# A change to a kernel

A Trainium2 kernel in Tile. Each change is traced through the code before it is run; then its result is given, and at the end why.

## The inputs

From the reference program:

~~~python
D_MODEL = 1024
BATCH = 1
SEQ = 512
DEPTH = 2
GRID_W = 64
CTX_LEN = 256
N_HEADS = 8
QK_NOPE = 64
QK_ROPE = 32
V_DIM = 64
Q_LORA = 256
KV_LORA = 128
ROPE_BASE = 10000.0
Q_BLOCK = 128
SGU_DIM = 256
SGU_HEADS = 4
CHUNK = 128
POOL_DIM = 256
POOL_WINDOWS = (2, 4, 8, 16)
N_POOL = len(POOL_WINDOWS)
POOL_GDIM = POOL_DIM // N_POOL
FOURIER_DIM = 256
FOURIER_HEADS = 4
ATTN_DIM = N_HEADS * V_DIM
MIX_DIM = ATTN_DIM + SGU_DIM + POOL_DIM + FOURIER_DIM
OFF_Q = 0
OFF_KV = OFF_Q + Q_LORA
OFF_KR = OFF_KV + KV_LORA
OFF_SGU = OFF_KR + QK_ROPE
OFF_POOL = OFF_SGU + 2 * SGU_DIM
OFF_FOURIER = OFF_POOL + POOL_DIM
IN_DIM = OFF_FOURIER + FOURIER_DIM
D_FF = ((8 * D_MODEL + 3 * 256 - 1) // (3 * 256)) * 256
LN_EPS = 1e-6
DEEPNORM_ALPHA = (2.0 * DEPTH) ** 0.25
DEEPNORM_BETA = (8.0 * DEPTH) ** -0.25
kernel_name = 'hybrid_parallel_mixer_dit'
~~~

The reference program's inputs, by name, type and shape:

~~~text
x: float32 [1, 512, 1024]
c: float32 [1, 1024]
ctx: float32 [1, 256, 1024]
c_ctx: float32 [1024]
w_mod: float32 [2, 1024, 6144]
b_mod: float32 [2, 6144]
w_in: float32 [2, 1024, 1440]
q_norm: float32 [2, 256]
w_uq: float32 [2, 256, 768]
kv_norm: float32 [2, 128]
w_uk: float32 [2, 128, 512]
w_uv: float32 [2, 128, 512]
sgu_ln_g: float32 [2, 256]
sgu_ln_b: float32 [2, 256]
w_spatial: float32 [2, 4, 128, 128]
b_spatial: float32 [2, 4, 128]
w_pool: float32 [2, 4, 64, 64]
pool_scale: float32 [2, 256]
w_fourier: float32 [2, 256, 256]
w_out: float32 [2, 1280, 1024]
ln1_g: float32 [2, 1024]
ln1_b: float32 [2, 1024]
w_ffn1: float32 [2, 1024, 2816]
w_ffn3: float32 [2, 1024, 2816]
w_ffn2: float32 [2, 2816, 1024]
ln2_g: float32 [2, 1024]
ln2_b: float32 [2, 1024]
~~~

## The kernel

This version passes the check below. Parts that the changes do not touch are left out, as marked.

~~~python
import math
from contextlib import ExitStack
import numpy as np
import concourse.bass as bass
import concourse.tile as tile
from concourse import mybir
from concourse.masks import make_identity
from concourse._compat import with_exitstack
F32 = mybir.dt.float32
F32R = mybir.dt.float32r
AF = mybir.ActivationFunctionType
ALU = mybir.AluOpType
AX = mybir.AxisListType.X
P = 128
D = 1024
KD = D // P
LX, LC = 512, 256
NTX, NTC = LX // P, LC // P
NT = NTX + NTC
LJ = LX + LC
NH = 8
DFF = 2816
NF = DFF // P
ALPHA = 4.0 ** 0.25
EPS = 1e-6
QSCALE = 96.0 ** -0.5
POOLW = (2, 4, 8, 16)
OA, OB, OD, OC = 0, 416, 928, 1184
NA, NB_, ND, NC_ = 416, 512, 256, 256
NAT = 448
UW = 1032
KO = (4, 5, 6, 7, 8, 9, 0, 1, 2, 3)
WW = 1032
PC, PX, PL = 8, 280, 800
FX, FC = LX // 2 + 2, LC // 2 + 2
def host_tables():
# ... lines 37 to 42 left out
    sgn = np.tile(np.repeat([-1.0, 1.0], 8), 2)
# ... lines 44 to 54 left out
    def dft(L):
        n = L // 2 + 2
        tt = np.arange(L)[:, None]
        k = np.arange(n)[None]
        a = 2 * np.pi * ((tt * k) % L) / L
        c, s = np.cos(a), np.sin(a)
        s[(2 * tt * k) % L == 0] = 0.0
        c[:, L // 2 + 1:] = 0.0
        s[:, L // 2:] = 0.0
        return np.stack([c, s], 1) / math.sqrt(L * 64.0)
    cnt = np.zeros((P, 2, 5, 8))
    e = np.arange(8)
    for gi, w in enumerate(POOLW):
# ... lines 68 to 80 left out
def hybrid_kernel(ctx: ExitStack, tc: tile.TileContext, out: bass.AP, g: dict):
    nc = tc.nc
    cp = ctx.enter_context(tc.tile_pool(name="cp", bufs=1))
    stp = ctx.enter_context(tc.tile_pool(name="stp", bufs=8))
    yp = ctx.enter_context(tc.tile_pool(name="yp", bufs=5))
    sp = ctx.enter_context(tc.tile_pool(name="sp", bufs=4))
    wp = ctx.enter_context(tc.tile_pool(name="wp", bufs=5))
    up = ctx.enter_context(tc.tile_pool(name="up", bufs=22))
    rvp = ctx.enter_context(tc.tile_pool(name="rvp", bufs=3))
    ps2 = ctx.enter_context(tc.tile_pool(name="ps2", bufs=2, space=bass.MemoryType.PSUM))
    ps1 = ctx.enter_context(tc.tile_pool(name="ps1", bufs=4, space=bass.MemoryType.PSUM))
    drp = ctx.enter_context(tc.tile_pool(name="drp", bufs=1, space=bass.MemoryType.DRAM))
    cnt = [0]
    def nm(s):
        cnt[0] += 1
        return f"{s}_{cnt[0]}"
    def U(dt=F32, n=UW):
        return up.tile([P, UW], dt, tag="U", name=nm("u"))[:, :n]
    def Y(n=512):
        return yp.tile([P, 512], F32, tag="Y", name=nm("y"))[:, :n]
    def ST(n):
        return stp.tile([P, 16], F32, tag="st", name=nm("st"))[:, :n]
    def BC():
        return U(n=D)
    def S4(n=UW):
        return sp.tile([P, UW], F32, tag="S4", name=nm("s4"))[:, :n]
    def W8():
        return wp.tile([P, 2, WW], F32R, tag="W8", name=nm("w8"))
    def PS():
        return ps1.tile([P, 512], F32, tag="S", name=nm("ps"))
    def PD():
        return ps2.tile([P, 2, 512], F32, tag="D", name=nm("pd"))
    scoped = [None]
    kT, ckvT = [], []
    def phase(kind):
        if scoped[0] is not None:
            scoped[0].__exit__(None, None, None)
            scoped[0] = None
        if kind is None:
            return
        scoped[0] = tc.tile_pool(name=nm(kind), bufs={"inp": 10, "att": 1, "ffn": 14}[kind], reuse_waits="tile")
        sc[0] = scoped[0].__enter__()
        if kind == "att":
            kT[:] = [sc[0].tile([P, 2, LJ], F32R, name=nm("kT")) for _ in range(3)]
            ckvT[:] = [sc[0].tile([P, 2, LJ], F32R, name=nm("ckvT"))]
    sc = [None]
    def I(dt=F32, n=UW):
        return sc[0].tile([P, UW], dt, tag="I", name=nm("i"))[:, :n]
    def FT(dt=F32, n=D):
        return sc[0].tile([P, UW], dt, tag="F", name=nm("f"))[:, :n]
    def E(dt=F32):
        return sc[0].tile([P, LJ], dt, tag="E", name=nm("e"), bufs=6)
    f = lambda ap: ap.bitcast(F32)
    A_ = nc.scalar
    V_ = nc.vector
    G_ = nc.gpsimd
    T_ = nc.tensor
    def split(hi, lo, src, eng=None):
        A_.copy(out=hi, in_=src)
        (eng or V_).tensor_tensor(out=lo, in0=src, in1=f(hi), op=ALU.subtract)
    def mm3(ps, lh, ll, rh, rl, start, stop):
        T_.matmul(ps, lhsT=ll, rhs=rh, start=start, stop=False)
        T_.matmul(ps, lhsT=lh, rhs=rl, start=False, stop=False)
        T_.matmul(ps, lhsT=lh, rhs=rh, start=False, stop=stop)
    WOFF = 100
    def wload(src, shape, gate=None):
        n = int(np.prod(shape))
        st = S4(n)
# ... lines 149 to 158 left out
    ident = cp.tile([P, P], F32, name="ident")
    make_identity(nc, ident)
    mhalf = cp.tile([P, 8], F32, name="mhalf")
    V_.memset(mhalf, -0.5)
    rq = cp.tile([P, LX], F32, name="rq")
    rk = cp.tile([P, 2, NTX, 32], F32, name="rk")
    cb = cp.tile([P, 2, P], F32, name="cb")
    ic = cp.tile([P, 2, 5, 8], F32, name="ic")
    modT = cp.tile([P, 2, 4, 2, KD], F32, name="modT")
    PV = cp.tile([P, 2, 41], F32, name="PV")
    sst = cp.tile([P, KD, 32], F32, name="sst")
    gd = drp.tile([2, 2, 2, D], F32, name="gd")
    xn = drp.tile([LX, D], F32, name="xn")
    xc = drp.tile([LC, D], F32, name="xc")
    rd = [[drp.tile([P, D], F32, name=f"rd{l}_{i}") for i in range(NT)] for l in range(2)]
    yd = [[drp.tile([P, LJ], F32, name=f"yd{l}_{i}") for i in range(NF)] for l in range(2)]
    bte = [cp.tile([P, 256], F32, name=f"bte{i}") for i in range(2)]
# ... lines 176 to 182 left out
    def params(l):
        pr = Y(P)
        r = 0
        for n, k in (("q_norm", 2), ("kv_norm", 1), ("ln1_g", 8), ("ln1_b", 8), ("ln2_g", 8), ("ln2_b", 8),
                     ("pool_scale", 2)):
            nc.sync.dma_start(out=pr[r:r + k], in_=g[n][l:l + 1, :].rearrange("o (k p) -> (o k) p", p=P))
            r += k
        nc.sync.dma_start(out=pr[r:r + 4], in_=g["b_spatial"][l])
        yield
        p = PS()
        T_.transpose(p[:, :41], pr[:41], ident[:41, :41])
        V_.tensor_copy(PV[:, l], p[:, :41])
    pv = lambda l, o, k: PV[:, l, o + k:o + k + 1]
    PQ, PKV, PG1, PB1, PG2, PB2, PPS, PBS = 0, 2, 3, 11, 19, 27, 35, 37
    def mods(l, types, c0, n, early=False, run_ahead=False, src_=None):
# ... lines 198 to 205 left out
        if early:
            for k in range(KD):
                w = U(n=4 * n)
                nc.sync.dma_start(out=w.rearrange("p (t c) -> p t c", t=2),
                                  in_=src[k, :, types[0]:types[0] + 2, c0:c0 + 2 * n])
                we.append([w[:, :2 * n], w[:, 2 * n:]])
            yield
        def wk(k):
            if early:
                return we[k]
            ws = []
            for ty in types:
                w = (src_ or S4)(n=2 * n)
                nc.sync.dma_start(out=w, in_=src[k, :, ty, c0:c0 + 2 * n])
                ws.append(w)
            return ws
        ps = None
# ... lines 223 to 225 left out
        ps = PS()
        for k in range(KD):
            ws = nx
            if not run_ahead:
                ws = wk(k) if k else nx
            for j in range(4):
                T_.matmul(ps[32 * j:32 * j + 32, :n], lhsT=sst[:, k, :], rhs=ws[j // 2][:, (j % 2) * n:(j % 2 + 1) * n],
                          start=(k == 0), stop=(k == KD - 1), tile_position=(0, 32 * j))
            if run_ahead and k < KD - 1:
                nx = wk(k + 1)
            yield
        m = Y(n)
        V_.tensor_tensor(out=m, in0=ps[:, :n], in1=bt, op=ALU.add)
        pt = None
        ni = n // P
        for i, ty in enumerate(types):
# ... lines 242 to 246 left out
            slot = {0: 0, 1: 1, 3: 2, 4: 3}[ty]
            if pt is None:
                pt = PS()
                for q in range(ni):
# ... lines 251 to 258 left out
    def run(gen):
        for _ in gen:
            pass
    filler = []
    def fill(n=1):
        while n and filler:
            try:
                next(filler[0])
                n -= 1
            except StopIteration:
                filler.pop(0)
    plan, ready, pos = [], {}, [0]
    def ahead(n):
        while pos[0] < min(n, len(plan)):
            key, thunk = plan[pos[0]]
            ready[key] = thunk()
            pos[0] += 1
    def getw(key, la=2):
        i = index[key]
        ahead(i + 1 + la)
        return ready.pop(key)
    index = {}
    def add(key, src, shape, gate=None):
        index[key] = len(plan)
        plan.append((key, lambda: wload(src, shape, gate)))
    def addraw(key, src, shape):
        def thunk():
            n = int(np.prod(shape))
            st = S4(n)
            nc.sync.dma_start(out=st.rearrange("p (a b) -> p a b", a=shape[0]), in_=src)
            return st
        index[key] = len(plan)
        plan.append((key, thunk))
    def fold(l, slot, s, pg, pb):
        ab = cp.tile([P, 2, KD], F32, name=nm("ab"))
        V_.tensor_tensor(out=ab[:, 0], in0=pg, in1=modT[:, l, slot + 1, s], op=ALU.mult)
        V_.tensor_tensor(out=ab[:, 1], in0=pb, in1=modT[:, l, slot + 1, s], op=ALU.mult)
        V_.tensor_tensor(out=ab[:, 1], in0=ab[:, 1], in1=modT[:, l, slot, s], op=ALU.add)
        return ab[:, 0], ab[:, 1]
    def to_hT(tiles, dst, Acol, Bcol, ks=range(KD)):
        n = len(tiles) * P
        for k in ks:
            ps = PS()
            for i, t in enumerate(tiles):
                T_.transpose(ps[:, i * P:(i + 1) * P], t[:, k * P:(k + 1) * P], ident)
            y = Y(n)
            A_.activation(out=y, in_=ps[:, :n], func=AF.Identity, scale=Acol[:, k:k + 1], bias=Bcol[:, k:k + 1])
            d = dst(k)
            split(d[:, 0], d[:, 1], y)
    def rstd(var, n, scale, out_):
        G_.tensor_scalar(out=out_, in0=var, scalar1=scale, scalar2=EPS, op0=ALU.mult, op1=ALU.add)
        G_.tensor_tensor(out=out_, in0=out_, in1=mhalf[:, :n], op=ALU.pow)
    def ln_stats(src, w):
        st = stp.tile([P, 4, 6], F32, tag="bn", name=nm("bn"))
        nch = (w + 511) // 512
        for i in range(nch):
            V_.bn_stats(out=st[:, i], in_=src[:, i * 512:min(w, (i + 1) * 512)])
        mv = ST(3)
        V_.bn_aggr(out=mv[:, 0:2], in_=st[:, :nch].rearrange("p a b -> p (a b)"))
        rstd(mv[:, 1:2], 1, 1.0, mv[:, 2:3])
        return mv
    def gates(l, which, s, src=None):
        t = (src or BC)()
        nc.sync.dma_start(out=t, in_=gd[l, which, s:s + 1, :].to_broadcast([P, D]))
        return t
    def lnbc(name, l, scale=None, src=None):
        t = (src or BC)()
        nc.sync.dma_start(out=t, in_=g[name][l:l + 1, :].to_broadcast([P, D]))
        if scale is not None:
            A_.mul(t, t, scale)
        return t
    class Stream:
        def __init__(self, s, l):
            self.s = s
            self.nt = NTX if s == 0 else NTC
            self.L = self.nt * P
            self.jt = NTC if s == 0 else 0
            self.off = self.jt * P
        def alloc(self, n, src=None):
            r = []
            if self.s == 0:
                for _ in range(n):
                    r.append((src or U)(F32R, 1024).rearrange("p (a b) -> p a b", a=2))
            else:
                for i in range(0, n, 2):
                    t = (src or U)(F32R, 1024).rearrange("p (k a b) -> p k a b", k=2, a=2)
                    r += [t[:, j] for j in range(min(2, n - i))]
            return r
    def inproj(l, groups, make_h):
        at = {}
# ... lines 349 to 352 left out
        for gi, grp in enumerate(groups):
            c0 = 0 if (l == 0 or grp[0][0].s == 0) else 256
            acc = []
            for i in range(0, len(grp), 2):
                if l == 1 or i < 4:
                    d = PD()
                    acc += [d[:, 0], d[:, 1]]
                else:
                    acc += [PS(), PS()]
            for k in range(KD):
                if k % 2 == 0:
                    w = getw(("A", l, gi, k), 1)
                if l == 0:
                    extras(k)
                make_h(k, grp)
                if l == 0 and k < 4:
                    fill(2)
                for (st, t), a in zip(grp, acc):
                    h = st.hT[k]
                    ts_ = slice(t * P, (t + 1) * P)
                    mm3(a[:, c0:NA], h[:, 0, ts_], h[:, 1, ts_], w[0][:, k % 2], w[1][:, k % 2], k == 0, k == KD - 1)
            if gi + 1 < len(groups):
                for k in range(NPRE):
                    make_h(k, groups[gi + 1])
            for i, ((st, t), ac) in enumerate(zip(grp, acc)):
                if i % 2 == 0:
                    u2 = U(n=2 * NAT).rearrange("p (a n) -> p a n", a=2)
                a = u2[:, i % 2]
                at[(st.s, t)] = a
                if i % 2:
                    A_.copy(out=a[:, c0:NA], in_=ac[:, c0:NA])
                else:
                    V_.tensor_copy(a[:, c0:NA], ac[:, c0:NA])
            ahead(index[("A", l, gi, 6)] + 3)
            if l == 0 and gi == 0:
                filler[:0] = later
            for st, t in grp:
                a = at[(st.s, t)]
                j = st.jt + t
                junk = Y(256)
                if c0 == 0:
                    A_.activation(out=junk, in_=a[:, 0:256], func=AF.Square, accum_out=ssq[:, j:j + 1])
                A_.activation(out=junk[:, :P], in_=a[:, 256:384], func=AF.Square, accum_out=ssq[:, 6 + j:7 + j])
            j0 = grp[0][0].jt + grp[0][1]
            j1 = j0 + len(grp)
            if len(grp) == NT:
                j0, j1 = 0, NT
            for i, n in ((0, 256), (6, 128)):
                G_.tensor_scalar(out=rs[:, i + j0:i + j1], in0=ssq[:, i + j0:i + j1], scalar1=1.0 / n, scalar2=EPS,
                                 op0=ALU.mult, op1=ALU.add)
                G_.tensor_tensor(out=rs[:, i + j0:i + j1], in0=rs[:, i + j0:i + j1], in1=mhalf[:, :j1 - j0], op=ALU.pow)
            for st, t in grp:
                a = at[(st.s, t)]
                j = st.jt + t
# ... lines 407 to 426 left out
        return at
    def chunk_b(l, streams):
        d0, d1 = PD(), PD()
        acc = {(0, 0): d0[:, 0], (0, 1): d0[:, 1], (0, 2): d1[:, 0], (0, 3): d1[:, 1]}
        if len(streams) > 1:
            for t in range(NTC):
                acc[(1, t)] = PS()
        for k in range(KD):
            if k % 2 == 0:
                w = getw(("B", l, k), 1)
            fill()
            for st in streams:
                for t in range(st.nt):
                    h = st.hT[k]
                    ts_ = slice(t * P, (t + 1) * P)
                    mm3(acc[(st.s, t)], h[:, 0, ts_], h[:, 1, ts_], w[0][:, k % 2], w[1][:, k % 2],
                        k == 0, k == KD - 1)
        sgb = Y().rearrange("p (a c) -> p a c", a=2)
        nc.sync.dma_start(out=sgb[:, 0], in_=g["sgu_ln_g"][l:l + 1, :].to_broadcast([P, 256]))
        nc.sync.dma_start(out=sgb[:, 1], in_=g["sgu_ln_b"][l:l + 1, :].to_broadcast([P, 256]))
        for st in streams:
            n = st.nt * 256
            v3 = lambda ap: ap.rearrange("p (n c) -> p n c", c=256)
# ... lines 450 to 456 left out
            for t in range(st.nt):
# ... lines 458 to 464 left out
                split(st.vn[0][:, t], st.vn[1][:, t], vy[:, t])
    def chunk_c(l, streams):
        ws = [getw(("C", l, 0), 0), getw(("C", l, 4), 0)]
        for st in streams[::-1]:
            n = st.nt * 256
            v3 = lambda ap: ap.rearrange("p (n c) -> p n c", c=256)
            if st.s == 0:
                st.f = v3(U(F32R, n)), v3(U(F32R, n))
            else:
                t = U(F32R, 2 * n)
                st.f = v3(t[:, :n]), v3(t[:, n:])
            fill()
            pd = PD().rearrange("p a b -> p (a b)")
            for t in range(st.nt):
                ts_ = slice(t * P, (t + 1) * P)
                for k in range(KD):
                    h = st.hT[k]
                    w = ws[k // 4]
                    mm3(pd[:, t * 256:(t + 1) * 256], h[:, 0, ts_], h[:, 1, ts_],
                        w[0][:, k % 4], w[1][:, k % 4], k == 0, k == KD - 1)
            v = lambda ap: ap.rearrange("p n c -> p (n c)")
            split(v(st.f[0]), v(st.f[1]), pd[:, :n])
    def chunk_d(l, streams):
        ws = [getw(("D", l, 0), 1), getw(("D", l, 4), 2)]
        pts = []
        for m in range(2):
            pt = I(n=PL)
            G_.memset(pt, 0.0)
            pts.append(pt)
            for st in streams:
                fill(2)
                ps = PS()
                ms = slice(m * P, (m + 1) * P)
                for k in range(KD):
                    h = st.hT[k]
                    w = ws[k // 4]
                    mm3(ps[:, :st.L], w[0][:, k % 4, ms], w[1][:, k % 4, ms], h[:, 0], h[:, 1], k == 0, k == KD - 1)
                o = PX if st.s == 0 else PC
                A_.copy(out=pt[:, o:o + st.L], in_=ps[:, :st.L])
        return pts
    def make_cq(st, at):
        st.cqT = st.alloc(2)
        for k in range(2):
            ps = PS()
            for t in range(st.nt):
                T_.transpose(ps[:, t * P:(t + 1) * P], at[(st.s, t)][:, k * P:(k + 1) * P], ident)
            split(st.cqT[k][:, 0], st.cqT[k][:, 1], ps[:, :st.L])
    def make_ckv(st, at):
        sl = slice(st.off, st.off + st.L)
        ps = PS()
        for t in range(st.nt):
            T_.transpose(ps[:, t * P:(t + 1) * P], at[(st.s, t)][:, 256:384], ident)
        split(ckvT[0][:, 0, sl], ckvT[0][:, 1, sl], ps[:, :st.L])
        ps = PS()
        for t in range(st.nt):
            T_.transpose(ps[:, t * P:(t + 1) * P], at[(st.s, t)][:, NAT - P:NAT], ident)
        split(kT[0][64:P, 0, sl], kT[0][64:P, 1, sl], ps[64:P, :st.L])
        for i in (1, 2):
            G_.tensor_copy(kT[i][64:P, :, sl], kT[0][64:P, :, sl])
    def qkv_weights(l):
# ... lines 525 to 527 left out
        V_.tensor_scalar(out=st4, in0=st4, scalar1=pv(l, PKV, 0), scalar2=None, op0=ALU.mult)
        wkv = W8()
        split(wkv[:, 0, :D], wkv[:, 1, :D], st4)
        wq = []
        for k in range(2):
# ... lines 533 to 536 left out
            V_.tensor_scalar(out=st4, in0=st4, scalar1=sc, scalar2=None, op0=ALU.mult)
            w = W8()
            sv = st4.rearrange("p (h c) -> p h c", h=NH)
            wv = [w[:, i, :D].rearrange("p (h c) -> p h c", h=NH) for i in range(2)]
            split(wv[0][:, :, 0:96], wv[1][:, :, 0:96], sv)
            for i in range(2):
                for d_, s_ in ((96, 72), (104, 64), (112, 88), (120, 80)):
                    G_.tensor_copy(wv[i][:, :, d_:d_ + 8], wv[i][:, :, s_:s_ + 8])
            wq.append(wv)
        return wkv, wq
    def values(wkv, vt, js):
        for j in js:
            ts_ = slice(j * P, (j + 1) * P)
            ps = PS()
            mm3(ps, ckvT[0][:, 0, ts_], ckvT[0][:, 1, ts_], wkv[:, 0, 512:D], wkv[:, 1, 512:D], True, True)
            v = U(F32R, 1024).rearrange("p (h a c) -> p h a c", h=NH, a=2)
            split(v[:, :, 0], v[:, :, 1], ps.rearrange("p (h c) -> p h c", h=NH))
            vt.append(v.rearrange("p h a c -> p h (a c)"))
    def make_k(hp, wkv, st):
        cs = slice(hp * P, (hp + 1) * P)
# ... lines 557 to 615 left out
        V_.reciprocal(out=rv[:, 2 * qp:2 * qp + 2, h % 2], in_=sm[:, 2:4])
# ... lines 617 to 636 left out
    def weigh(st, h, qp, pts, vt, pr):
        nk = NT if st.s == 0 else NTC
        av = PS()
        for k in range(nk):
            for a in (1, 0):
                T_.matmul(av[:, 0:256], lhsT=vt[k][:, h, :], rhs=pts[k // 2][:, a, (k % 2) * 256:(k % 2 + 1) * 256],
                          start=(k == 0 and a == 1), stop=(k == nk - 1 and a == 0))
        r0 = 64 * (h % 2)
        qs = slice(qp * 256, (qp + 1) * 256)
        y = Y(256)
        A_.copy(out=y[0:64], in_=av[64:128, 0:256])
        V_.tensor_tensor(out=pr[r0:r0 + 64, qs], in0=av[0:64, 0:256], in1=y[0:64], op=ALU.add)
    QE, ME, NPOOL = G_, G_, 1
    WCN = (9, 1, 1, 1, 1, 1, 1, 1)
    XPREP = 2
    LAGS = ((1, 2), (3, 4))
    def attention(st, vt, wkv, wq):
# ... lines 654 to 683 left out
        for i, (h, qp) in enumerate(steps):
            if h % 2 == 0 and qp == 0:
                rv[h // 2] = rvp.tile([P, NTX, 2], F32, tag="rv", name=nm("rv"))
# ... lines 687 to 697 left out
        for i in range(len(steps), len(steps) + lag):
# ... lines 699 to 702 left out
            yield
    def spatial(l, streams):
        ws4 = S4(512)
        nc.sync.dma_start(out=ws4.rearrange("p (g q) -> p g q", g=4), in_=g["w_spatial"][l].rearrange("g p q -> p g q"))
# ... lines 707 to 711 left out
        for st in streams:
            n = st.nt
            for gi in range(4):
                gs = slice(gi * 64, gi * 64 + 64)
                ws_ = slice(gi * P, (gi + 1) * P)
                ps = PS()
                o = ps[:, :n * 64].rearrange("p (n c) -> p n c", c=64)
                mm3(o, wT[:, 0, ws_], wT[:, 1, ws_], st.vn[0][:, :, gs], st.vn[1][:, :, gs], True, True)
                V_.scalar_tensor_tensor(out=st.u[:, :, gs], in0=o, scalar=pv(l, PBS, gi), in1=st.u[:, :, gs],
                                        op0=ALU.add, op1=ALU.mult)
            for m in range(2):
# ... lines 723 to 725 left out
                split(st.mix[4 + m][:, 0], st.mix[4 + m][:, 1], ps[:, :st.L])
    def pool_sums(l, streams, pts):
        both = len(streams) > 1
        lo = 0 if both else PX - 8
        dds = {}
        rng = slice(lo + 8, PL - 8)
        for m in range(2):
            p, a, b = pts[m], I(n=PL), I(n=PL)
            eng = V_ if m == 0 else G_
            def add(o, i0, s0, s1, e, rows=slice(0, P)):
                eng.tensor_tensor(out=o[rows, lo + e:PL - e], in0=i0[rows, lo + e - s0:PL - e - s0],
                                  in1=i0[rows, lo + e + s1:PL - e + s1], op=ALU.add)
# ... lines 738 to 747 left out
            V_.scalar_tensor_tensor(out=d[:, rng], in0=b[:, rng], scalar=ic[:, m, 4, 0:1], in1=p[:, rng],
                                    op0=ALU.mult, op1=ALU.subtract)
            for st in streams:
                for ct in (0, 2):
                    o = (PX if st.s == 0 else PC) + (0 if ct == 0 else st.L - 8)
                    e8 = slice(o, o + 8)
                    G_.tensor_tensor(out=d[:, e8], in0=b[:, e8], in1=ic[:, m, ct], op=ALU.mult)
                    G_.tensor_tensor(out=d[:, e8], in0=d[:, e8], in1=p[:, e8], op=ALU.subtract)
            for st in streams:
                o = PX if st.s == 0 else PC
                dd = st.alloc(1, I)[0]
# ... lines 759 to 761 left out
    def pool_proj(l, streams, dds):
        wst = Y(256)
        G_.memset(wst, 0.0)
        for gi in range(4):
            r = 64 * (gi % 2)
            nc.sync.dma_start(out=wst[r:r + 64, (gi // 2) * P + r:(gi // 2) * P + r + 64], in_=g["w_pool"][l, gi])
        wb = yp.tile([P, 512], F32R, tag="Y", name=nm("y")).rearrange("p (a n) -> p a n", a=2)
        split(wb[:, 0], wb[:, 1], wst)
        for m in range(2):
            for st in streams:
                dd = dds[(m, st.s)]
                ps = PS()
# ... lines 774 to 778 left out
    def fourier(l, streams):
        Z = {}
        for st in streams:
            F = FX if st.s == 0 else FC
            tab = g["t_fx"] if st.s == 0 else g["t_fc"]
            tw = []
            for t0 in range(0, st.nt, 2):
                tw.append(wload(tab[t0 * P:(t0 + 2) * P].rearrange("(a p) c n -> p a c n", p=P), (2, 2, F)))
            for m in range(2):
                ms = slice(m * P, (m + 1) * P)
# ... lines 789 to 800 left out
        nc.sync.dma_start(out=wf.rearrange("p (k n) -> p k n", k=2), in_=g["w_fourier"][l].rearrange("(k p) n -> p k n", p=P))
        gw = W8()
        for cs in range(2):
            ps = PS()
# ... lines 805 to 809 left out
        for st in streams:
            F = FX if st.s == 0 else FC
            st.mix[8:10] = st.alloc(2)
            for m in range(2):
# ... lines 814 to 823 left out
                H = st.L // 2
# ... lines 825 to 828 left out
    def res_ln1(l, st, t, acc, gbc, src):
        r = src()
        V_.tensor_tensor(out=r, in0=acc, in1=gbc, op=ALU.mult)
        return ln1(l, st, t, r)
    def ln1(l, st, t, r):
        run(ln1_steps(l, st, t, r))
        return r
    def ln1_steps(l, st, t, r):
        rows = slice(t * P, (t + 1) * P)
        bn = stp.tile([P, 4, 6], F32, tag="bn", name=nm("bn"))[:, :2]
# ... lines 839 to 850 left out
        V_.bn_aggr(out=mv[:, 0:2], in_=bn.rearrange("p a b -> p (a b)"))
        rstd(mv[:, 1:2], 1, 1.0, mv[:, 2:3])
        yield
        V_.tensor_scalar(out=r, in0=r, scalar1=mv[:, 0:1], scalar2=mv[:, 2:3], op0=ALU.subtract, op1=ALU.mult)
    def fold2(l, st):
        return fold(l, 2, st.s, PV[:, l, PG1:PG1 + 8], PV[:, l, PB1:PB1 + 8])
    def residual(n, bc):
        y = FT()
        G_.tensor_tensor(out=y, in0=n, in1=bc[0], op=ALU.mult)
        G_.tensor_tensor(out=y, in0=y, in1=bc[1], op=ALU.add)
        return y
    def wout_mm(l, st, gp):
        acc = [PD(), PD()]
        for k in KO:
            w = getw(("O", l, st.s, gp, k))
            for i in range(2):
                t = 2 * gp + i
                ts_ = slice(t * P, (t + 1) * P)
                for hf in range(2):
                    hs = slice(hf * 512, (hf + 1) * 512)
                    mm3(acc[i][:, hf], st.mix[k][:, 0, ts_], st.mix[k][:, 1, ts_], w[0][:, hs], w[1][:, hs],
                        k == KO[0], k == KO[-1])
        return [a.rearrange("p a b -> p (a b)") for a in acc]
    def wout_ctx(l, st):
        gbc = gates(l, 0, st.s)
        rs = [U(n=D) for _ in range(2)]
        for hf in range(2):
            hs = slice(hf * 512, (hf + 1) * 512)
            pd = PD()
            for k in KO[::2]:
                w = getw(("O", l, st.s, hf, k))
                for a in range(2):
                    m = st.mix[k + a]
                    for i in range(2):
                        ts_ = slice(i * P, (i + 1) * P)
                        mm3(pd[:, i], m[:, 0, ts_], m[:, 1, ts_], w[0][:, a], w[1][:, a], k + a == KO[0], k + a == KO[-1])
                yield
            for i in range(2):
                V_.tensor_tensor(out=rs[i][:, hs], in0=pd[:, i], in1=gbc[:, hs], op=ALU.mult)
            yield
        for i in range(2):
            for _ in ln1_steps(l, st, i, rs[i]):
                yield
            nc.sync.dma_start(out=xc[i * P:(i + 1) * P], in_=rs[i])
    NCONV, NLAST = 3, 4
    DVE_LN = ((1, 1), (2, 0), (2, 1))
    gbox = []
    def ffn_last(l, st, t, accs, ya, gb, bc, final, res, tail):
        nq, w = (4, 256) if tail else (2, 512)
        tt = None if final else FT()
        bn = stp.tile([P, 4, 6], F32, tag="bn", name=nm("bn"))[:, :nq]
        for q in range(nq):
            hs = slice(q * w, (q + 1) * w)
            ps = accs[q * w // 512][:, q * w % 512:q * w % 512 + w]
            if final:
                V_.tensor_tensor(out=ya[:, hs], in0=ps, in1=ya[:, hs], op=ALU.add)
            else:
                V_.tensor_tensor(out=tt[:, hs], in0=ps, in1=gb[:, hs], op=ALU.mult)
                V_.tensor_tensor(out=ya[:, hs], in0=ya[:, hs], in1=tt[:, hs], op=ALU.add)
            V_.bn_stats(out=bn[:, q], in_=ya[:, hs])
        mv = ST(4)
        V_.bn_aggr(out=mv[:, 0:2], in_=bn.rearrange("p a b -> p (a b)"))
        rstd(mv[:, 1:2], 1, 1.0, mv[:, 2:3])
        rows = slice(t * P, (t + 1) * P)
        if tail:
            for hf in range(2):
                hs = slice(hf * 512, (hf + 1) * 512)
                V_.scalar_tensor_tensor(out=ya[:, hs], in0=ya[:, hs], scalar=mv[:, 0:1], in1=bc[0][:, hs],
                                        op0=ALU.subtract, op1=ALU.mult)
            for hf in range(2):
                hs = slice(hf * 512, (hf + 1) * 512)
                V_.scalar_tensor_tensor(out=ya[:, hs], in0=ya[:, hs], scalar=mv[:, 2:3], in1=bc[1][:, hs],
                                        op0=ALU.mult, op1=ALU.add)
                nc.sync.dma_start(out=out[0, rows, hs], in_=ya[:, hs])
            return
        V_.scalar_tensor_tensor(out=mv[:, 3:4], in0=mv[:, 0:1], scalar=-1.0, in1=mv[:, 2:3],
                                op0=ALU.mult, op1=ALU.mult)
        if not final:
            A_.activation(out=ya, in_=ya, func=AF.Identity, scale=mv[:, 2:3], bias=mv[:, 3:4])
            if st.s == 0:
                q = FT()
                G_.tensor_tensor(out=q, in0=ya, in1=bc[0], op=ALU.mult)
                G_.tensor_tensor(out=q, in0=q, in1=bc[1], op=ALU.add)
                nc.sync.dma_start(out=xn[rows], in_=q)
            res[(st.s, t)] = ya
            return
        for hf in range(2):
            hs = slice(hf * 512, (hf + 1) * 512)
            if (t, hf) in DVE_LN:
                V_.scalar_tensor_tensor(out=ya[:, hs], in0=ya[:, hs], scalar=mv[:, 0:1], in1=bc[0][:, hs],
                                        op0=ALU.subtract, op1=ALU.mult)
                V_.scalar_tensor_tensor(out=ya[:, hs], in0=ya[:, hs], scalar=mv[:, 2:3], in1=bc[1][:, hs],
                                        op0=ALU.mult, op1=ALU.add)
                nc.sync.dma_start(out=out[0, rows, hs], in_=ya[:, hs])
                continue
            A_.activation(out=ya[:, hs], in_=ya[:, hs], func=AF.Identity, scale=mv[:, 2:3], bias=mv[:, 3:4])
            G_.tensor_tensor(out=ya[:, hs], in0=ya[:, hs], in1=bc[0][:, hs], op=ALU.mult)
            G_.tensor_tensor(out=ya[:, hs], in0=ya[:, hs], in1=bc[1][:, hs], op=ALU.add)
            nc.sync.dma_start(out=out[0, rows, hs], in_=ya[:, hs])
    def up_forms(l, ft):
        s1, s3 = getw(("1", l, ft), 2), getw(("3", l, ft), 2)
        lo, hi = slice(0, 512), slice(512, 1024)
        with tc.high_priority(offset=WOFF):
            wa = W8()
            split(wa[:, 0, :D], wa[:, 1, :D], s1)
            d = Y()
            V_.tensor_tensor(out=d, in0=s1[:, lo], in1=s3[:, lo], op=ALU.subtract)
            V_.tensor_tensor(out=s3[:, lo], in0=s3[:, lo], in1=s3[:, hi], op=ALU.add)
            wb = W8()
            split(wb[:, 0, :D], wb[:, 1, :D], s3)
            V_.tensor_tensor(out=s1[:, lo], in0=s3[:, lo], in1=s1[:, lo], op=ALU.subtract)
            V_.tensor_tensor(out=s1[:, hi], in0=s1[:, hi], in1=s1[:, lo], op=ALU.subtract)
            wc = W8()
            split(wc[:, 0, :D], wc[:, 1, :D], s1)
            wd = FT(F32R, D).rearrange("p (a n) -> p a n", a=2)
            split(wd[:, 0], wd[:, 1], d)
        f2 = lambda w, o: (w[:, 0, o:o + 512].rearrange("p (k f) -> p k f", k=4),
                           w[:, 1, o:o + 512].rearrange("p (k f) -> p k f", k=4))
        return dict(a11=f2(wa, 0), a12=f2(wa, 512), s1=f2(wb, 0), a22=f2(wb, 512), s2=f2(wc, 0), s4=f2(wc, 512),
                    s3=f2(wd, 0))
    def wout_ffn(l, streams, final, hook=None):
        X = streams[0]
        both = len(streams) > 1
        N = 384 if both else 256
        col = {(0, 0): 0, (0, 1): 128, (0, 2): N, (0, 3): N + 128, (1, 0): 256, (1, 1): N + 256}
        def pieces(n, src):
            r = []
            if both:
                return [src(F32R, 2 * N).rearrange("p (a b) -> p a b", a=2) for _ in range(n)]
            for i in range(0, n, 2):
                t = src(F32R, 4 * N).rearrange("p (k a b) -> p k a b", k=2, a=2)
                r += [t[:, 0], t[:, 1]]
            return r[:n]
        R, Y32 = [None, None], [None, None]
        def half(hv, xt, ct):
            R[hv] = pieces(KD, U)
            Y32[hv] = [FT(F32, 2 * N).rearrange("p (a b) -> p a b", a=2) for _ in range(4)]
            for k in range(KD):
                ps = PS()
                for i, t in enumerate(xt + ct):
# ... lines 991 to 997 left out
        def conv(hv, ft, w1, w3):
            p1, p3 = PS(), PS()
            for ps, w in ((p1, w1), (p3, w3)):
                for k in range(KD):
                    mm3(ps[:, :N], w[0][:, k], w[1][:, k], R[hv][k][:, 0], R[hv][k][:, 1], k == 0, k == KD - 1)
            y = Y(N)
            A_.activation(out=y, in_=p1[:, :N], func=AF.Silu)
            V_.tensor_tensor(out=y, in0=p3[:, :N], in1=y, op=ALU.mult)
            nc.sync.dma_start(out=yd[l][ft][:, hv * N:(hv + 1) * N], in_=y)
        def spool(st, t, n):
            nc.sync.dma_start(out=rd[l][st.jt + t], in_=n)
        gbc = gates(l, 0, 0, FT)
        a, b = fold2(l, X)
        acc = wout_mm(l, X, 0)
        n0 = [res_ln1(l, X, i, acc[i], gbc, FT) for i in range(2)]
        ns = []
        if both:
            C = streams[1]
            ac, bcc = fold2(l, C)
            for i in range(C.nt):
                n = FT()
                nc.sync.dma_start(out=n, in_=xc[i * P:(i + 1) * P])
                ns.append(n)
        half(0, n0, ns[:1])
        for i in range(2):
# ... lines 1023 to 1025 left out
        acc = wout_mm(l, X, 1)
        n1 = [res_ln1(l, X, 2 + i, acc[i], gbc, FT) for i in range(2)]
        w13 = []
        for ft in range(2):
            w13.append((getw(("1", l, ft), 1), getw(("3", l, ft), 1)))
        for ft in range(2):
            conv(0, ft, *w13[ft])
# ... lines 1033 to 1037 left out
        for ft in range(2):
            conv(1, ft, *w13[ft])
        for ft in range(2, NCONV):
            w13.append((getw(("1", l, ft), 1), getw(("3", l, ft), 1)))
            for hv in range(2):
                conv(hv, ft, *w13[ft])
        if both:
            TT = pieces(6, U) + pieces(6, FT)
        else:
            TT = pieces(12, U)
# ... lines 1048 to 1051 left out
                V_.tensor_tensor(out=o, in0=i0, in1=i1, op=ALU.subtract)
                split(t[k][:, 0], t[k][:, 1], o)
        B11, B21, B22 = R[0][0:4], R[0][4:8], R[1][4:8]
        def prod(ps, A, B, first, last=False):
            for k in range(4):
                for i, (u, v) in enumerate(((1, 0), (0, 1), (0, 0))):
                    T_.matmul(ps, lhsT=A[u][:, k], rhs=B[k][:, v], start=first and k == 0 and i == 0,
                              stop=last and k == 3 and i == 2, skip_group_check=True)
        passes = [[(X, t) for t in range(4)]] if final else [[(C, 0), (C, 1), (X, 0)], [(X, 1), (X, 2), (X, 3)]]
        def feat(pi, ft):
            tiles = passes[pi]
            n = len(tiles) * P
            y = Y(n)
            i = 0
            while i < len(tiles):
                st, t = tiles[i]
                c, m = col[(st.s, t)], 1
                while i + m < len(tiles) and col[(tiles[i + m][0].s, tiles[i + m][1])] == c + m * P:
                    m += 1
                nc.sync.dma_start(out=y[:, i * P:(i + m) * P], in_=yd[l][ft][:, c:c + m * P])
                i += m
            w2 = getw(("2", l, pi, ft), 1)
            d = U(F32R, 2 * n).rearrange("p (a b) -> p a b", a=2)
            split(d[:, 0], d[:, 1], y)
            return d, w2
        def unit(ft, w):
            pd = PD()
            A, Bk = pd[:, 0, :N], pd[:, 1, :N]
            ps = PS()[:, :N]
            sa = FT(F32, 2 * N).rearrange("p (a b) -> p a b", a=2)
            su = FT(F32, 2 * N).rearrange("p (a b) -> p a b", a=2)
            prod(A, w["a11"], B11, True)
            A_.copy(out=sa[:, 0], in_=A)
            prod(ps, w["a12"], B21, True, True)
            V_.tensor_tensor(out=sa[:, 0], in0=sa[:, 0], in1=ps, op=ALU.add)
            A_.activation(out=sa[:, 0], in_=sa[:, 0], func=AF.Silu)
            yield
            prod(A, w["s2"], T2, False)
            A_.copy(out=su[:, 0], in_=A)
            yield
            prod(Bk, w["s3"], T3, True)
            prod(A, w["s1"], T1, False)
            A_.copy(out=su[:, 1], in_=A)
            V_.tensor_tensor(out=su[:, 1], in0=su[:, 1], in1=Bk, op=ALU.add)
            yield
            prod(A, w["s4"], B22, False, True)
            A_.activation(out=sa[:, 1], in_=A, func=AF.Silu)
            V_.tensor_tensor(out=sa[:, 1], in0=sa[:, 1], in1=su[:, 1], op=ALU.mult)
            yield
            prod(Bk, w["a22"], T4, False, True)
            V_.tensor_tensor(out=su[:, 0], in0=su[:, 0], in1=Bk, op=ALU.add)
            V_.tensor_tensor(out=sa[:, 0], in0=sa[:, 0], in1=su[:, 0], op=ALU.mult)
            yield
            nc.sync.dma_start(out=yd[l][ft][:, :2 * N], in_=sa.rearrange("p a b -> p (a b)"))
        prev, old = None, None
        wn = up_forms(l, NCONV)
        gb = {}
        for ft in range(NCONV, NF):
            if ft == NF - 4:
                gb = {st.s: gates(l, 1, st.s, FT) for st in streams}
                if final:
                    gbox.append(gb[0])
            cur = unit(ft, wn)
            next(cur)
            if ft + 1 < NF:
                wn = up_forms(l, ft + 1)
            if prev:
                next(prev)
            next(cur)
            if prev:
                next(prev)
            next(cur)
            if prev:
                run(prev)
            prev = cur
        first = feat(0, 0)
        run(prev)
        lb = (lnbc("ln2_g", l, None, FT), lnbc("ln2_b", l, None, FT)) if final else \
            (lnbc("ln2_g", l, ALPHA, FT), lnbc("ln2_b", l, ALPHA, FT))
        bc = lnbc("ln1_g", l, ALPHA, FT), lnbc("ln1_b", l, ALPHA, FT)
        if not final:
            filler.extend([mods(1, (0, 1), 0, 512, run_ahead=True, src_=U), mods(1, (2, 3), 0, 512, run_ahead=True, src_=U),
                           mods(1, (4, 5), 0, 512)])
        res = {}
        nx = first
        for pi, tiles in enumerate(passes):
            accs, ya = [], []
            for c in "sdds" if final else ("dds" if pi == 0 else "sdd"):
                if c == "d":
                    pd = PD()
                    accs.append([pd[:, 0], pd[:, 1]])
                else:
                    accs.append([PS(), PS()])
            def mm(i, fts, ds):
                for hf in range(2):
                    hs = slice(hf * 512, (hf + 1) * 512)
                    for ft, (d, w2) in zip(fts, ds):
                        mm3(accs[i][hf], d[:, 0, i * P:(i + 1) * P], d[:, 1, i * P:(i + 1) * P], w2[0][:, hs],
                            w2[1][:, hs], ft == 0, ft == NF - 1)
            for ft in range(NF - NLAST):
                d = nx
                if ft + 1 < NF - NLAST:
                    nx = feat(pi, ft + 1)
                for i in range(len(tiles)):
                    mm(i, [ft], [d])
                if not final and (pi == 0 or ft < 6):
                    fill(1)
                if hook and pi and ft == 6:
                    hook(res, 0)
                if ft == 8:
                    for st, t in tiles:
                        y = FT()
                        nc.sync.dma_start(out=y, in_=rd[l][st.jt + t])
                        G_.tensor_tensor(out=y, in0=y, in1=bc[0], op=ALU.mult)
                        G_.tensor_tensor(out=y, in0=y, in1=bc[1], op=ALU.add)
                        ya.append(y)
            fts = list(range(NF - NLAST, NF))
            ds = [feat(pi, ft) for ft in fts]
            for i, (st, t) in enumerate(tiles):
                mm(i, fts, ds)
                if i == len(tiles) - 1 and pi + 1 < len(passes):
                    nx = feat(pi + 1, 0)
                ffn_last(l, st, t, accs[i], ya[i], gb[st.s], lb, final, res, final and i == len(tiles) - 1)
                if hook and pi and i == 1:
                    hook(res, 1)
        return res
    X, C = Stream(0, 0), Stream(1, 0)
    allg = [(X, t) for t in range(NTX)] + [(C, t) for t in range(NTC)]
    agroups = [[allg], [allg[4:6], allg[0:2], allg[2:4]]]
    for l in range(2):
        wi = g["w_in"][l]
        rows = lambda k, n, c, m, src=wi: src[k * P:(k + n) * P, c:c + m].rearrange("(a p) n -> p a n", p=P)
        for gi, grp in enumerate(agroups[l]):
            c0 = 0 if (l == 0 or grp[0][0].s == 0) else 256
            for k in range(0, KD, 2):
                add(("A", l, gi, k), rows(k, 2, OA + c0, NA - c0), (2, NA - c0))
        for k in range(0, KD, 2):
            add(("B", l, k), rows(k, 2, OB, NB_), (2, NB_))
        for c, o in (("D", OD), ("C", OC)):
            for k in range(0, KD, 4):
                add((c, l, k), rows(k, 4, o, 256), (4, 256))
        for st in ([C, X] if l == 0 else [X]):
            if st is C:
                for hf in range(2):
                    for k in KO[::2]:
                        add(("O", l, 1, hf, k), rows(k, 2, hf * 512, 512, g["w_out"][l]), (2, 512))
                continue
            for gp in range(st.nt // 2):
                for k in KO:
                    add(("O", l, st.s, gp, k), g["w_out"][l][k * P:(k + 1) * P, :], (D,))
        for ft in range(NF):
            for n in ("1", "3"):
                src = g["w_ffn" + n][l][:, ft * P:(ft + 1) * P].rearrange("(k p) f -> p k f", p=P)
                if ft < NCONV:
                    add((n, l, ft), src, (KD, P))
                else:
                    addraw((n, l, ft), src, (KD, P))
        for pi in range(2 if l == 0 else 1):
            for ft in range(NF):
                add(("2", l, pi, ft), g["w_ffn2"][l][ft * P:(ft + 1) * P, :], (D,), gbox if l == 1 else None)
    phase("inp")
    toks = {(st.s, t): I(n=D) for st, t in allg}
    def xload(hf, grp):
        for st, t in grp:
            nc.sync.dma_start(out=toks[(st.s, t)][:, hf * 512:(hf + 1) * 512],
                              in_=g["x" if st.s == 0 else "ctx"][0, t * P:(t + 1) * P, hf * 512:(hf + 1) * 512])
    xload(0, allg[:4])
    ma = mods(0, (0, 1), 0, 256, early=True)
    next(ma)
    ahead(2)
    mb = mods(0, (0, 1), 512, 256, early=True)
    xload(0, allg[4:])
    next(mb)
    xload(1, allg)
    run(ma)
    filler.append(mb)
    later = [mods(0, (2, 3), 0, 512), mods(0, (4, 5), 0, 512)]
    pars = [params(0), params(1)]
    AB = {}
    made = set()
    NPRE = 2
    def make_h(k, grp):
        if (k, grp[0]) in made:
            return
        made.add((k, grp[0]))
        for st in (X, C):
            ts_ = [t for s_, t in grp if s_ is st]
            if not ts_:
                continue
            if len(st.hT) <= k:
                st.hT += st.alloc(1 if st.s == 0 else 2)
            sl = slice(ts_[0] * P, (ts_[-1] + 1) * P)
            to_hT([toks[(st.s, t)] for t in ts_], lambda kk: st.hT[kk][:, :, sl], *AB[st.s], ks=[k])
    def extras(k):
        if k == 4:
            fill(1)
        if k == 6:
            for t, n in ((rq, "t_rq"), (rk, "t_rk"), (cb, "t_cb"), (ic, "t_cnt")):
                nc.sync.dma_start(out=t, in_=g[n])
            for p in pars:
                next(p)
    def hook(res, i):
        grp = HOOK[i]
        if not AB:
            while len(filler) > 2:
                fill(1)
            for s_ in (C, X):
                made.clear()
                AB[s_.s] = fold(1, 0, s_.s, PV[:, 0, PG2:PG2 + 8], PV[:, 0, PB2:PB2 + 8])
                s_.hT = []
        toks.update(res)
        for k in range(KD):
            make_h(k, grp)
    HOOK = [allg[4:6], allg[0:2]]
    for st in (X, C):
        st.hT = []
    AB.update({st.s: (modT[:, 0, 1, st.s], modT[:, 0, 0, st.s]) for st in (X, C)})
    for l in range(2):
        last = l == 1
        streams = [X, C]
        act = streams if l == 0 else [X]
        for st in act:
            st.mix = [None] * 10
        at = inproj(l, agroups[l], make_h)
        if l == 0:
            for p in pars:
                run(p)
        if l == 1:
            phase("inp")
        chunk_b(l, act)
        pts = chunk_d(l, act)
        dds = pool_sums(l, act, pts)
        ahead(index[("C", l, 4)] + 1)
        for st in act:
            st.mix[4:6] = st.alloc(2)
        spatial(l, act)
        for st in act:
# ... lines 1289 to 1297 left out
        chunk_c(l, act)
        fill(99)
        if l == 0:
            make_cq(C, at)
# ... lines 1302 to 1338 left out
        AB.clear()
        toks.update(wout_ffn(l, act, last, None if last else hook))
    phase(None)
_INS = ['x', 'c', 'ctx', 'c_ctx', 'w_mod', 'b_mod', 'w_in', 'q_norm', 'w_uq', 'kv_norm', 'w_uk', 'w_uv',
        'sgu_ln_g', 'sgu_ln_b', 'w_spatial', 'b_spatial', 'w_pool', 'pool_scale', 'w_fourier', 'w_out',
        'ln1_g', 'ln1_b', 'w_ffn1', 'w_ffn3', 'w_ffn2', 'ln2_g', 'ln2_b']
def kernel(**inputs):
    import concourse.bacc as _bacc
# ... lines 1347 to 1350 left out
    for name in _INS + list(tabs):
        a = np.ascontiguousarray(tabs[name] if name in tabs else inputs[name])
        arrays[f"in_{name}_dram"] = a
        args[name] = nc.dram_tensor(f"in_{name}_dram", a.shape, mybir.dt.from_np(a.dtype), kind="ExternalInput").ap()
    out = nc.dram_tensor("out_0_dram", (1, LX, D), F32, kind="ExternalOutput").ap()
# ... lines 1356 to 1360 left out
~~~

## The check

Each version is built for the chip and then run in the instruction-level simulator with its race detector on. The run must end, and the outputs must be finite and agree with the reference within bounds. A version can fail by a data race, a semaphore race, a deadlock, NaN or inf, wrong values, a read of memory that it has not written, or a refusal by the build. The simulator fills memory that was never written with NaN and refuses most reads of bytes that still belong to an earlier tile. Tile gives a tile its slot at its first write; tiles of one tag take their slots in the order in which the code first writes them, while other ready work may be reordered; a deadlock over slots is found when the kernel is built.

## Change 1, to the kernel above

~~~diff
--- before.py
+++ after.py
@@ -371,8 +371,7 @@
                     h = st.hT[k]
                     ts_ = slice(t * P, (t + 1) * P)
                     mm3(a[:, c0:NA], h[:, 0, ts_], h[:, 1, ts_], w[0][:, k % 2], w[1][:, k % 2], k == 0, k == KD - 1)
-            if gi + 1 < len(groups):
-                for k in range(NPRE):
+                if gi + 1 < len(groups):
                     make_h(k, groups[gi + 1])
             for i, ((st, t), ac) in enumerate(zip(grp, acc)):
                 if i % 2 == 0:
@@ -894,7 +893,6 @@
             nc.sync.dma_start(out=xc[i * P:(i + 1) * P], in_=rs[i])
     NCONV, NLAST = 3, 4
     DVE_LN = ((1, 1), (2, 0), (2, 1))
-    gbox = []
     def ffn_last(l, st, t, accs, ya, gb, bc, final, res, tail):
         nq, w = (4, 256) if tail else (2, 512)
         tt = None if final else FT()
@@ -1070,7 +1068,12 @@
                     m += 1
                 nc.sync.dma_start(out=y[:, i * P:(i + m) * P], in_=yd[l][ft][:, c:c + m * P])
                 i += m
-            w2 = getw(("2", l, pi, ft), 1)
+            s2 = getw(("2", l, pi, ft), 2 if ft < NF - 2 else 1)
+            w2 = W8()
+            if final:
+                V_.tensor_tensor(out=s2, in0=s2, in1=gb[0], op=ALU.mult)
+            split(w2[:, 0, :D], w2[:, 1, :D], s2)
+            w2 = w2[:, 0, :D], w2[:, 1, :D]
             d = U(F32R, 2 * n).rearrange("p (a b) -> p a b", a=2)
             split(d[:, 0], d[:, 1], y)
             return d, w2
@@ -1108,9 +1111,7 @@
         gb = {}
         for ft in range(NCONV, NF):
             if ft == NF - 4:
-                gb = {st.s: gates(l, 1, st.s, FT) for st in streams}
-                if final:
-                    gbox.append(gb[0])
+                gb.update({st.s: gates(l, 1, st.s, FT) for st in streams})
             cur = unit(ft, wn)
             next(cur)
             if ft + 1 < NF:
@@ -1154,10 +1155,11 @@
                     nx = feat(pi, ft + 1)
                 for i in range(len(tiles)):
                     mm(i, [ft], [d])
-                if not final and (pi == 0 or ft < 6):
-                    fill(1)
-                if hook and pi and ft == 6:
-                    hook(res, 0)
+                if hook:
+                    if len(filler) > 1:
+                        fill(1)
+                    if pi and 5 <= ft < 5 + KD:
+                        hook(res, ft - 5)
                 if ft == 8:
                     for st, t in tiles:
                         y = FT()
@@ -1172,8 +1174,6 @@
                 if i == len(tiles) - 1 and pi + 1 < len(passes):
                     nx = feat(pi + 1, 0)
                 ffn_last(l, st, t, accs[i], ya[i], gb[st.s], lb, final, res, final and i == len(tiles) - 1)
-                if hook and pi and i == 1:
-                    hook(res, 1)
         return res
     X, C = Stream(0, 0), Stream(1, 0)
     allg = [(X, t) for t in range(NTX)] + [(C, t) for t in range(NTC)]
@@ -1208,7 +1208,7 @@
                     addraw((n, l, ft), src, (KD, P))
         for pi in range(2 if l == 0 else 1):
             for ft in range(NF):
-                add(("2", l, pi, ft), g["w_ffn2"][l][ft * P:(ft + 1) * P, :], (D,), gbox if l == 1 else None)
+                addraw(("2", l, pi, ft), g["w_ffn2"][l][ft * P:(ft + 1) * P, :].rearrange("p (a n) -> p a n", a=2), (2, 512))
     phase("inp")
     toks = {(st.s, t): I(n=D) for st, t in allg}
     def xload(hf, grp):
@@ -1229,13 +1229,10 @@
     pars = [params(0), params(1)]
     AB = {}
     made = set()
-    NPRE = 2
     def make_h(k, grp):
-        if (k, grp[0]) in made:
-            return
-        made.add((k, grp[0]))
         for st in (X, C):
-            ts_ = [t for s_, t in grp if s_ is st]
+            ts_ = [t for s_, t in grp if s_ is st and (k, s_.s, t) not in made]
+            made.update((k, st.s, t) for t in ts_)
             if not ts_:
                 continue
             if len(st.hT) <= k:
@@ -1250,19 +1247,16 @@
                 nc.sync.dma_start(out=t, in_=g[n])
             for p in pars:
                 next(p)
-    def hook(res, i):
-        grp = HOOK[i]
+    def hook(res, k):
         if not AB:
-            while len(filler) > 2:
+            while len(filler) > 1:
                 fill(1)
             for s_ in (C, X):
                 made.clear()
                 AB[s_.s] = fold(1, 0, s_.s, PV[:, 0, PG2:PG2 + 8], PV[:, 0, PB2:PB2 + 8])
                 s_.hT = []
         toks.update(res)
-        for k in range(KD):
-            make_h(k, grp)
-    HOOK = [allg[4:6], allg[0:2]]
+        make_h(k, allg[4:6] + allg[0:1])
     for st in (X, C):
         st.hT = []
     AB.update({st.s: (modT[:, 0, 1, st.s], modT[:, 0, 0, st.s]) for st in (X, C)})
~~~

### Trace

1. The hunks in order.
- H1 (`inproj`): `make_h(k, groups[gi + 1])` moves into the k loop, all 8 k; touches U tiles (`hT`), `PS()`, `Y`.
- H2: `gbox` removed.
- H3 (`feat`): `getw` returns a raw S4 tile `s2`, lookahead 2 (1 for ft ≥ 20); the `W8()`, gate multiply and `split` move into `feat`.
- H4: `gb.update(...)` instead of rebinding.
- H5: `fill(1)` only while `len(filler) > 1`; `hook(res, ft - 5)` for pass 1, ft 5..12.
- H6: the late `hook(res, 1)` removed.
- H7: keys `("2", …)` become `addraw`, shape (2, 512), tag S4 (4 slots).
- H8: `made` keyed per (k, stream, tile); `NPRE` removed.
- H9: `hook` drains to one filler and builds one k for C0, C1, X0.

2. H2, H4, H7: names and shapes. The thunk loads 1024 columns into `S4(1024)` and returns `st`, shape [128, 1024]. `gb[0]` is an `FT()` tile of width D, also [128, 1024], both SBUF fp32, a legal VectorE `tensor_tensor`. `gb` is filled at ft == 18; the first `feat(0, 0)` follows that loop, so the gate exists. `wload` (partly left out) is now always called with `gate=None`. `mm` indexes `w2[0][:, hs]`, which the tuple supports. The gate is applied only when `final`, matching `ffn_last`, which skips `gb` when final. Closed.

3. H3: does the lookahead overfill S4? At unit ft = 20, `up_forms(21)` calls `getw(("3", l, 21), 2)`, which issues ("2",0,0) and ("2",0,1). S4 then holds s1, s3 and two raw tiles: 4 of 4. s1 and s3 are consumed in that same call. In `feat(ft)` three tiles are live, ft..ft+2, and ft is split at once. At ft = 21 of pass 0, lookahead 1 holds ("2",1,0) until `nx = feat(pi + 1, 0)`. At ft = 21 of pass 1, the next key is ("A",1,0,0), a `wload` into W8: four `w2` plus one is 5 of 5, and the four are read by `mm(i, fts, ds)`, which needs nothing from that fifth tile. No cycle here.

4. H5, H9: which fillers run when? `filler` holds three `mods`; each yields 8 times in its k loop (lines 223–225 and the tail are left out). Pass 0 has 18 fills: 8 for mods(1,(0,1)), call 9 finishes it and starts mods(1,(2,3)), which yields through call 16. Call 17 finishes it, pops it and takes the first `next` of mods(1,(4,5)); the list then has length 1 and filling stops. If the unseen lines add one yield each, the same start falls at pass 1, ft = 0. Either way `fill` pops the exhausted generator and advances the next one in the same call, so mods(1,(4,5)) is started and then suspended. `modT[:, 1, 0/1]` is written before `fold(1, 0, …)` at the first hook. The data order holds.

5. What does the suspended generator hold? On the printed lines its first yield comes after `ps = PS()` and four matmuls with `start=(k == 0)`, so one ps1 bank is written and stays live until k = 7 and `m = ps + bt`. Without `run_ahead`, `wk(k)` is loaded only on resumption, so its two S4 tiles for k = 0 are released. It also may hold `bt` (left out). If a yield in lines 223–225 comes first, it holds `nx` instead: 2 S4 tiles, plus three from `feat`'s lookahead of 2, which makes 5 against 4 slots. The generator resumes only at the next `fill`: `inproj` fills only for l == 0, so that is `chunk_b` of layer 1.

6. ps1 count in pass 0 ("dds"): tile 2 holds 2 banks, mods(2,3)'s `ps`, its tail `pt`, then the new `ps`. At call 17 the tail frees its banks without needing later work. Count ≤ 4.

7. ps1 count in pass 1 ("sdd"): `accs[0]` = 2 banks until `ffn_last`, the suspended `ps` = 1, and one bank is free. Each hook call makes one `PS()` for X0 and one for C0, C1, each read by `A_.activation` at once. They rotate through the free bank. Serial, not stuck. The passing code had the same occupancy from ft = 5 on only if its six further fills left mods(4,5) open: on the printed lines alone call 17 gives k = 0, call 18 k = 1, six more give k = 2..7. So there `ps` also stayed live until the tail ran in `chunk_b`. The ps1 occupancy is unchanged, and with one bank free it closes in `inproj` too, since l == 1 uses `PD()` for `acc`.

8. Resumption in `chunk_b` of layer 1. Now k = 1..7 remain. `chunk_b` has 8 `fill()` calls: seven for k = 1..7, each `wk(k)` taking two S4 tiles read at once by matmuls; the eighth runs the tail. Source `S4` outlives `phase("inp")`. Whether `bt` sits in `Y` or S4 is left out. S4 in that span carries only transient `wload` staging. The gates and `modT` slots 2–3 are needed after `fill(99)`. Closed on the printed lines.

9. H8, H9: `hT` coverage in layer 1. Hook k = 0..7 writes X0 columns 0:128 and C 0:256; `res` holds (1,0), (1,1), (0,0) from pass 0. `made.clear()` runs before any new entry. Group 0 (C0, C1): all made; H1 calls `make_h(k, X0, X1)`, leaving `ts_ = [1]`, slice 128:256. Group 1: H1 builds X2, X3, slice 256:512. All columns are written before their matmuls. `AB` is cleared before `wout_ffn` and refilled by the hook. `toks` for X1..X3 come from the returned `res`, FT tiles, all read before `phase("inp")`.

10. U count during pass 1 (22 slots). Hook allocations: X `alloc(1)` per k gives 8; C `alloc(2)` at k = 0, 2, 4, 6 gives 4; total 12, live into layer 1. `feat` adds `d`: 2 in the steady loop, 4 in the tail plus none further. R and TT are dead after the units. 12 + 4 = 16 ≤ 22. The passing code also held these 12, with X's allocated later.

11. FT count in pass 1 (14 slots), at most: gb 2, lb 2, bc 2, pass-0 results 3, `ya` 3, `tt`, `q`: 14, transient ones released by their own readers. The results C0, C1 now live to ft = 12 instead of 6; `ya` loads at ft = 8 make at most 12. X0 is released earlier than before. No overflow.

12. Layer 1, H3 with `final`: `feat(0, 0)` comes before `run(prev)`; `w2` needs a W8 slot. `prev` (unit 21) holds wa, wb, wc; unit 20's were fully read by its `run`. 3 + 1 = 4 ≤ 5. At the tail, four `w2` and the plan ends. Y use in the hook is two transient tiles beside `feat`'s `y`.

13. Weighing. No certain fault on the printed lines. The riskiest new state is mods(1,(4,5)) suspended after one step while `feat` keeps three raw S4 tiles: it is closed by the printed order, where the first `yield` follows the k = 0 matmuls that release `nx`, and by one spare ps1 bank. An unseen `bt` in S4 would make 4 of 4, tight but moving; an unseen early yield would make 5 against 4 slots. The forecast is a pass, with a slot deadlock as the main alternative.

Verdict before the run: it passes the check (chance of passing: 62 in 100).

### Result

The version passed the check. It also gave the right result on a Trainium2 chip.

## Why change 1 passed

A near version deadlocked:

~~~text
DeadlockException: Deadlock detected!
Tile w8_1368_8652 (needed by I-8653, InstTensorCopy from kernel.py::139) is waiting for a slot of tag 'W8' of pool 'wp' (bufs=5); all of that tag's slots are held by w8_1354_8613, w8_1358_8624, w8_1362_8634, w8_1363_8638, w8_1367_8648.
Tile s4_1408_8902 (needed by I-8904, InstDMACopy from kernel.py::153) is waiting for a slot of tag 'S4' of pool 'sp' (bufs=4); all of that tag's slots are held by s4_1357_8622, s4_1389_8812, s4_1395_8841, s4_1401_8870.
Tile pd_1384_8787 (needed by I-8788, InstMatmult from kernel.py::142) is waiting for a slot of tag 'D' of pool 'ps2' (bufs=2); all of that tag's slots are held by pd_1227_7933, pd_1228_7934.
[cut]
~~~

From that version to this one:

~~~diff
--- before.py
+++ after.py
@@ -1069,5 +1069,5 @@
                 nc.sync.dma_start(out=y[:, i * P:(i + m) * P], in_=yd[l][ft][:, c:c + m * P])
                 i += m
-            s2 = getw(("2", l, pi, ft), 2)
+            s2 = getw(("2", l, pi, ft), 2 if ft < NF - 2 else 1)
             w2 = W8()
             if final:
~~~

The tight place is tag W8 (`bufs=5`) at the end of layer 0, pass 1. `ds = [feat(pi, ft) for ft in fts]` keeps four `w2` tiles (ft 18 to 21), and the plan keys after `("2", 0, 1, 21)` are `wload`s for layer 1. `feat` runs `getw` before `w2 = W8()`, so prefetched weights take their slots first.

With `2 if ft < NF - 2 else 1`, only `("A", 1, 0, 0)` is issued early. The write order is w2(18), w2(19), w2(20), A0, w2(21): five tiles in five slots.

With lookahead 2, ft 20 issues A0 and ft 21 issues `("A", 1, 0, 2)`, so w2(21) is sixth. The tile numbers fit: likely w8_1354, w8_1358 and w8_1363 are `w2`, w8_1362 and w8_1367 are the prefetches, and w8_1368 is w2(21), whose source s4_1357 stays held. The prefetches are read by `inproj` matmuls that need `PD()` slots; pd_1227 and pd_1228 hold both until ft 21 is accumulated. The other three `w2` likely stay held because their last readers are written behind ft 21 in `mm(0, fts, ds)`; the message is cut there.

The rule comes from the code and the message: tiles of one tag live together must not exceed `bufs`. The chip run also gave the right result.

The trace in hindsight. Step 3 decided it: four `w2` plus one prefetch is 5 of 5 W8 slots. Step 13 ranked the suspended `mods(1, (4, 5), …)` as riskiest; the near version shows the slot with no margin was W8.

A false detail, step 3: `getw(("3", l, 21), 2)` "issues ("2",0,0) and ("2",0,1)". It issues only ("2",0,1); `getw(("1", l, 21), 2)` issues ("2",0,0). The S4 count of 4 stands. Step 12 overcounts: unit 21 no longer needs `wa` at `feat(0, 0)`, since `w["a11"]` and `w["a12"]` are read before that unit's first `yield`; its 4 of 5 is an upper bound, so the conclusion holds.

Step 3 assumed one W8 tile per `wload`, and steps 4, 5, 8 and 13 rested on left-out lines of `mods`. The pass settles those doubts: neither `bt` nor an unseen yield closes a slot cycle.

To carry over. When a change alters a prefetch depth or moves a `W8()` allocation behind its `getw`, list the tiles of that tag in write order across the phase boundary. Check that prefetches read only by the next phase, plus the tiles the current phase holds together, fit in `bufs`.
